# A change to a kernel

A Trainium2 kernel in raw Bass for eight cores. Each change is traced through the code before it is run; then its result is given, and at the end why.

## The inputs

From the reference program:

~~~python
D_MODEL = 1024
BATCH = 1
SEQ = 256
DEPTH = 1
MIX_WIDTH = D_MODEL
ATT_HEADS = 8
ATT_HEAD_DIM = 64
IDX_HEADS = 8
IDX_DIM = 64
TOPK_MAX = 256
RET_HEADS = 4
RET_QK_DIM = 128
RET_V_DIM = 128
ROPE_THETA = 10000.0
Q_BLOCK = 128
RET_CHUNK = 128
PEER_HEADS = 8
PEER_NKEYS = 128
PEER_KEY_DIM = 256
PEER_HALF = PEER_KEY_DIM // 2
PEER_TOPK = 16
N_EXPERTS = PEER_NKEYS * PEER_NKEYS
N_MOD = 6
EPS = 1e-6
IN_SPLITS = (ATT_HEADS * ATT_HEAD_DIM, ATT_HEADS * ATT_HEAD_DIM, ATT_HEADS * ATT_HEAD_DIM,
             IDX_HEADS * IDX_DIM, IDX_DIM, IDX_HEADS,
             RET_HEADS * RET_QK_DIM, RET_HEADS * RET_QK_DIM, RET_HEADS * RET_V_DIM, RET_HEADS * RET_V_DIM)
IN_COLS = (3 * ATT_HEADS * ATT_HEAD_DIM + IDX_HEADS * IDX_DIM + IDX_DIM + IDX_HEADS
           + 2 * RET_HEADS * RET_QK_DIM + 2 * RET_HEADS * RET_V_DIM)
kernel_name = "hymba_dsa_retnet_peer_adaln"
_drawn_inputs = setup_inputs
def setup_inputs(seed: int = 0) -> dict:
    key = jax.random.key(seed)
    ks = jax.random.split(key, 13)
    f = jnp.float32
    d = D_MODEL
    nrm = jax.random.normal
    return {
        "x": nrm(ks[0], (BATCH, SEQ, d), f),
        "c": nrm(ks[1], (BATCH, d), f),
        "w_ada": nrm(ks[2], (DEPTH, d, N_MOD * d), f) * (0.5 * d ** -0.5),
        "b_ada": 0.01 * nrm(ks[3], (DEPTH, N_MOD * d), f),
        "norm_mix_g": 1.0 + 0.01 * nrm(ks[4], (DEPTH, d), f),
        "w_in": nrm(ks[5], (DEPTH, d, IN_COLS), f) * d ** -0.5,
        "w_out": nrm(ks[6], (DEPTH, MIX_WIDTH, d), f) * MIX_WIDTH ** -0.5,
        "norm_ffn_g": 1.0 + 0.01 * nrm(ks[7], (DEPTH, d), f),
        "w_pq": nrm(ks[8], (DEPTH, d, PEER_HEADS * PEER_KEY_DIM), f) * d ** -0.5,
        "sub_keys": nrm(ks[9], (DEPTH, PEER_HEADS, 2, PEER_NKEYS, PEER_HALF), f) * PEER_HALF ** -0.5,
        "u_emb": nrm(ks[10], (DEPTH, N_EXPERTS, d), f) * d ** -0.5,
        "v_emb": nrm(ks[11], (DEPTH, N_EXPERTS, d), f) * PEER_HEADS ** -0.5,
        "norm_final_g": 1.0 + 0.01 * nrm(ks[12], (d,), f),
    }
def setup_inputs(seed=0):
    import zlib
    import numpy as np
    out = dict(_drawn_inputs(seed))
    spreads = {}
    factors = {'b_ada': 4.701, 'norm_mix_g': 8.0, 'norm_ffn_g': 26.604, 'norm_final_g': 33.309}
    for name, (base, spread) in spreads.items():
        noise = np.random.default_rng([zlib.crc32(name.encode()), seed]).standard_normal(out[name].shape)
        drawn = base * np.exp(spread * noise) if base else spread * noise
        out[name] = __import__('jax').numpy.asarray(drawn.astype(out[name].dtype))
    for name, factor in factors.items():
        out[name] = (out[name] * factor).astype(out[name].dtype)
    return out
~~~

## The kernel

This version passes the check below. Parts that the changes do not touch are left out, as marked.

~~~python
from contextlib import ExitStack
import numpy as np
import concourse.bass as bass
from concourse import mybir
F32 = mybir.dt.float32
U32 = mybir.dt.uint32
ALU = mybir.AluOpType
ACT = mybir.ActivationFunctionType
AX_X = mybir.AxisListType.X
CORES = 8
P = 128
D = 1024
KC = D // P
T = 256
TC = T // P
TO = T // CORES
TE = T + TO
G = P // TO
DQ = D // G
ATT_H, ATT_D = 8, 64
RET_H, RET_D = 4, 128
TOPK = min(256, T // 4)
PEER_H, NKEYS, PTOP = 8, 128, 16
QUADS = PEER_H // G
N_EXPERTS = NKEYS * NKEYS
N_MOD = 6
SH_M, SC_M, GT_M, SH_F, SC_F, GT_F = range(N_MOD)
EPS = 1e-6
NEG = -1.0e30
TAKEN = -3.0e38
UNIT = 2048
PITCH = UNIT + 64
RING = 14
LHS_RING = 4
W_IN = ("qi", "ka", "qa", "va", "kr", "qr", "vr", "gr")
ROW_MODS = (GT_M, SC_F, SH_F)
STREAM = (("mod", SC_M), ("mod", SH_M), ("in", "qi"), ("in", "ka"), ("modT", GT_M), ("in", "qa"), ("in", "va"),
          ("in", "kr"), ("modT", SC_F), ("in", "qr"), ("in", "vr"), ("modT", SH_F), ("in", "gr"), ("out", 0), ("pq", 0),
          ("pq", 1), ("gate", GT_F))
UNITS_OF = {"mod": 4, "modT": 4, "in": 2, "out": 4, "pq": 4, "gate": 2}
FIRST_UNIT = {}
USER = []
# ... lines 43 to 46 left out
        USER.append((_pe, sum(u[0] == _pe for u in USER) + 1))
N_UNITS = len(USER)
PE_UNITS = sum(u[0] for u in USER)
N_GATHERS = QUADS * PTOP
TAIL = N_UNITS + N_GATHERS
TAIL_K = KC // 2
EIDS_AT = (0, PTOP // 2, PTOP)
FFN_GAIN_ROW = N_MOD * G
FIN_GAIN_ROW = FFN_GAIN_ROW + G
N_ROWS = FIN_GAIN_ROW + G
OWN = dict(c=(0, 8), half=(8, 10), quarter=(10, 14), row=(14, 15), token_of=(15, 16), token=(16, 17), decay=(17, 18),
           row_of_chunk=(18, 20))
OWN_W = 20
TAB = dict(att=(0, 128), ret=(128, 384))
TAB_W = 384
OWN_TAB = dict(att=(0, 64), ret=(64, 192))
KIWI = ATT_D + ATT_H
def build(nc, own_in, xT, stream, gate_whole, gate_halves, keys_in, rows_in, cols_in, kiwi_in, tables, experts, out):
    with ExitStack() as ctx:
        def sb(name, *dims, dt=F32):
            return ctx.enter_context(nc.sbuf_tensor(name, [P, *dims], dt))
        def sem(name):
            return ctx.enter_context(nc.semaphore(name))
        ring = [sb(f"ring{s}", UNIT) for s in range(RING)]
# ... lines 71 to 73 left out
        ident, same_token = sb("ident", P), sb("same_token", P)
# ... lines 75 to 77 left out
        rows = sb("rows", DQ)
# ... lines 79 to 81 left out
        c_col, c_tmp, c_row = sb("c_col", KC), sb("c_tmp", KC), sb("c_row", D)
# ... lines 83 to 85 left out
        mod = sb("mod", N_MOD, DQ)
        gains = sb("gains", 2, DQ)
        mix_scale, mix_shift = sb("mix_scale", KC), sb("mix_shift", KC)
        x_own = sb("x_own", DQ)
        shared_w = 6400
        shared = sb("shared", shared_w)
        top = [0]
        def part(*dims, again=False):
            if again:
                top[0] = 0
            n = int(np.prod(dims))
            at = top[0]
            top[0] += n
            assert top[0] <= shared_w, top[0]
            v = shared[:, at:at + n]
            if len(dims) == 2:
                v = v.rearrange("p (a b) -> p a b", a=dims[0])
            return v
# ... lines 104 to 113 left out
        gained, out_row = u_prod[:, DQ:2 * DQ], u_prod[:, 2 * DQ:3 * DQ]
# ... lines 115 to 123 left out
        row_max, row_sum = sb("row_max", QUADS), sb("row_sum", QUADS)
        mixT = sb("mixT", KC, TO)
        inner, innerT = sb("inner", T), sb("innerT", TC, P)
        gate, centred, ret, sq_junk = sb("gate", P), sb("centred", P), sb("ret", P), sb("sq_junk", P)
        g_mean, g_var = sb("g_mean", 1), sb("g_var", 1)
        x1, hf, hfT, wide_junk = sb("x1", DQ), sb("hf", DQ), sb("hfT", 2, P), sb("wide_junk", DQ)
        ss, rs, eps = sb("ss", 1), sb("rs", 1), sb("eps", 1)
        val = sb("val", QUADS * 2, PTOP)
        idx, idx_f = sb("idx", QUADS * 2, PTOP, dt=U32), sb("idx_f", QUADS * 2, PTOP)
        cval, cpos, cpos_8 = sb("cval", QUADS, PTOP), sb("cpos", QUADS, PTOP, dt=U32), sb("cpos_8", 8, dt=U32)
        rank, rank_f = sb("rank", QUADS * 2, PTOP, dt=U32), sb("rank_f", QUADS * 2, PTOP)
        pick_key = sb("pick_key", QUADS * 2, PTOP)
        eid = sb("eid", N_GATHERS, dt=U32)
# ... lines 137 to 140 left out
        ps = ctx.enter_context(nc.psum_tensor("ps", [P, 8, 512], F32))
        def owned(name):
            return own[:, OWN[name][0]:OWN[name][1]]
        def tb(name):
            return tab[:, TAB[name][0]:TAB[name][1]]
        def own_tb(name):
            return own_tab[:, OWN_TAB[name][0]:OWN_TAB[name][1]]
        iota = key_at[:, 0:PTOP]
        def unit(n):
            return ring[n % RING]
        def tail_block(k):
            at = k - TAIL_K
            return unit(TAIL + at // 2)[:, D * (at % 2):D * (at % 2) + D]
        def made(part):
            return units_used, USER[FIRST_UNIT[part] + UNITS_OF[part[0]] - 1][1]
        def used(n):
            pe, count = USER[n] if n < N_UNITS else (True, PE_UNITS + n - N_UNITS + 1)
            return units_used if pe else mod_units_used, count
        MEAN, GAINS, C_ROW, X_OWN, OWN_ROWS = 7, 2, (0, 1), 3, 0
        MOD = {SC_M: 6, SH_M: 5, GT_M: 0, SC_F: 1, SH_F: 3, GT_F: 4}
        MODT = {SC_M: 3, SH_M: 4}
        KI_RAW, WI, KI, KIT = 7, 6, 4, 4
        Q = {"qi": 5, "qa": 6, "qr": 6}
        QT = {"qi": 3, "qa": 6, "qr": 6}
        KEYS = (0, 1)
        KT = {"ka": (4, 3), "kr": (5, 4)}
        VALUES = (2, 7)
        INDEX, ISC, LOGITS, PROBT, ATT = 7, 5, 5, 4, 3
        INNER, INNERT, GR, RET, RETT = 3, 4, 5, 6, 4
        MIXED, SUMS, HFT, QRYT, SCORE = 5, 6, 4, 7, 3
        QRY = (2, 6)
        SPREAD, EXPERTS = (0, 1), 5
        own_loaded, x_loaded = sem("own_loaded"), sem("x_loaded")
        counted, ident_ready, token_rows_ready = sem("counted"), sem("ident_ready"), sem("token_rows_ready")
        distance_ready, decay_exp = sem("distance_ready"), sem("decay_exp")
        x_own_ready, x_own_copied = sem("x_own_ready"), sem("x_own_copied")
        own_tab_ready, own_tab_copied = sem("own_tab_ready"), sem("own_tab_copied")
        rows_cleared, rows_loaded, cols_loaded = sem("rows_cleared"), sem("rows_loaded"), sem("cols_loaded")
        kiwi_loaded, tab_loaded = sem("kiwi_loaded"), sem("tab_loaded")
        keys_loaded = sem("keys_loaded")
        slot_loaded = [sem(f"slot_loaded{s}") for s in range(RING)]
        gathered = [sem(f"gathered{s}") for s in range(RING)]
        tail_loaded = [sem(f"tail_loaded{k}") for k in range(TAIL_K, KC)]
        last_loaded = sem("last_loaded")
        units_used, mod_units_used = sem("units_used"), sem("mod_units_used")
        v_chain, s_chain = sem("v_chain"), sem("s_chain")
        c_exp, c_ready, means_ready = sem("c_exp"), sem("c_ready"), sem("mean_w_ready")
        squared, mean_ready, eps_ready, root_ready = (sem("squared"), sem("mean_ready"), sem("eps_ready"),
                                                      sem("root_ready"))
        gains_ready, gains_copied = sem("gains_ready"), sem("gains_copied")
        mod_ready, mod_copied, modT_ready = sem("mod_ready"), sem("mod_copied"), sem("modT_ready")
        gate_ready = sem("gate_ready")
        affine_ready, h_even, h_odd = sem("affine_ready"), sem("h_even"), sem("h_odd")
        ki_raw_ready, ki_raw_copied, c_spread, c_row_copied = (sem("ki_raw_ready"), sem("ki_raw_copied"), sem("c_spread"),
                                                               sem("c_row_copied"))
        mod_col_ready = sem("mod_col_ready")
        ki_ready, ki_rotated, wi_ready, wi_copied = sem("ki_ready"), sem("ki_rotated"), sem("wi_ready"), sem("wi_copied")
        q_rotated = {w: sem(f"{w}_rotated") for w in ("qi", "qa", "qr")}
# ... lines 199 to 213 left out
        x1_squares, x1_sums, x1_root = sem("x1_squares"), sem("x1_sums"), sem("x1_root")
        hf_ready, hfT_ready, hfT_copied = sem("hf_ready"), sem("hfT_ready"), sem("hfT_copied")
        qry_copied, qryT_ready, qryT_copied, score_copied = (sem("qry_copied"), sem("qryT_ready"), sem("qryT_copied"),
                                                             sem("score_copied"))
        scored = sem("scored")
        spread_ready, spread_copied = sem("spread_ready"), sem("spread_copied")
        eid_ready, gate_low, gate_exp = sem("eid_ready"), sem("gate_low"), sem("gate_exp")
        dot_ready, gelu_ready, lhs_ready = sem("dot_ready"), sem("gelu_ready"), sem("lhs_ready")
        x2_squares, x2_sums, x2_root = sem("x2_squares"), sem("x2_sums"), sem("x2_root")
        x2_scale, out_ready, out_scaled, stored = sem("x2_scale"), sem("out_ready"), sem("out_scaled"), sem("stored")
        def gather_landed(e, j):
            e.wait_ge(gathered[j % RING], 16 * (j // RING + 1))
        block = ctx.enter_context(nc.Block())
        @block.sync
        def _(sp):
            sp.dma_start(own[:], own_in).then_inc(own_loaded, 16)
            for n in range(N_UNITS):
                if n >= RING:
                    sp.wait_ge(*used(n - RING))
                if n == FIRST_UNIT["in", "qi"]:
                    sp.dma_start(tab[:], tables).then_inc(tab_loaded, 16)
                sp.dma_start(unit(n)[:], stream[n, :, 0:UNIT]).then_inc(slot_loaded[n % RING], 16)
            sp.wait_ge(out_ready, 1)
            sp.dma_start(out[:, 0:P], out_row[:, 0:P]).then_inc(stored, 16)
            sp.wait_ge(stored, 32)
        @block.gpsimd
        def _(pool):
            pool.iota(key_at[:], [[1, T]], base=0, channel_multiplier=0, allow_small_or_imprecise_dtypes=True
                      ).then_inc(counted, 1)
            pool.iota(token_at[:], [[0, G], [1, TO]], base=0, channel_multiplier=0, allow_small_or_imprecise_dtypes=True
                      ).then_inc(counted, 1)
            pool.memset(rows[:], 0.0).then_inc(rows_cleared, 1)
            pool.dma_start(in_cols[:], cols_in).then_inc(cols_loaded, 16)
            pool.wait_ge(rows_cleared, 1)
            pool.dma_start(rows[0:N_ROWS, :], rows_in).then_inc(rows_loaded, 16)
            pool.dma_start(kiwi[:], kiwi_in).then_inc(kiwi_loaded, 16)
            for j in range(N_GATHERS):
                n = N_UNITS + j
                if j in EIDS_AT:
                    pool.wait_ge(eid_ready, EIDS_AT.index(j) + 1)
                pool.wait_ge(*used(n - RING))
                pool.indirect_dma_start(out=unit(n)[:], out_offset=None, in_=experts,
                                        in_offset=bass.IndirectOffsetOnAxis(ap=eid[:, j:j + 1], axis=0)
                                        ).then_inc(gathered[j % RING], 16)
            for k in range(TAIL_K, KC - 1):
                if k % 2 == 0:
                    pool.wait_ge(*used(TAIL + (k - TAIL_K) // 2 - RING))
                pool.dma_start(tail_block(k), gate_whole[k - TAIL_K]).then_inc(tail_loaded[k - TAIL_K], 16)
            for half, landed in enumerate((tail_loaded[-1], last_loaded)):
                pool.dma_start(tail_block(KC - 1)[:, D // 2 * half:D // 2 * half + D // 2], gate_halves[half]
                               ).then_inc(landed, 16)
        @block.scalar
        def _(e):
            def copy(to, source, done):
                e.activation(to, source, ACT.Copy).then_inc(done, 1)
            e.dma_start(h[:], xT).then_inc(x_loaded, 16)
            e.wait_ge(own_loaded, 16)
            e.activation(c_tmp[:], owned("c"), ACT.Exp, scale=-1.0).then_inc(c_exp, 1)
# ... lines 272 to 276 left out
            for i in range(2):
                half = slice(i * KC // 2, (i + 1) * KC // 2)
                e.activation(squares[:, half, :], h[:, half, :], ACT.Square).then_inc(squared, 1)
            e.wait_ge(x_own_ready, 1)
            copy(x_own[:], ps[:, X_OWN, 0:DQ], x_own_copied)
# ... lines 282 to 298 left out
            copy(kiT[:], ps[:, KIT, 0:T], kiT_copied)
            def copy_keys(w, to):
                for c in range(TC):
                    e.wait_ge(kT_ready[w], c + 1)
                    copy(to[:, :, P * c:P * c + P], ps[:, KT[w][c], :].rearrange("p (g s) -> p g s", g=4), kT_copied[w])
            def copy_values(w, to):
                e.wait_ge(*made(("in", w)))
                for c in range(TC):
                    copy(to[:, c, :], ps[:, VALUES[c], :], v_copied[w])
# ... lines 308 to 323 left out
            e.wait_ge(*made(("in", "gr")))
            e.dma_start(keys, keys_in).then_inc(keys_loaded, 16)
            e.activation(gate[:], ps[:, GR, 0:P], ACT.Exp, scale=-1.0).then_inc(gr_exp, 1)
            e.wait_ge(g_eps, 1)
# ... lines 328 to 333 left out
            e.wait_ge(x1_sums, 1)
            e.activation(rs[:], ps[:, SUMS, 0:1], ACT.Sqrt, bias=eps[:]).then_inc(x1_root, 1)
            e.wait_ge(hfT_ready, 1)
            copy(hfT[:], ps[:, HFT, 0:T].rearrange("p (i t) -> p i t", i=2), hfT_copied)
# ... lines 338 to 340 left out
            for q in range(QUADS):
# ... lines 342 to 344 left out
                copy(qryT[:, q, :], ps[:, QRYT, 2 * P * q:2 * P * q + 2 * P], qryT_copied)
                e.wait_ge(scored, q + 1)
                copy(score[:, 2 * q:2 * q + 2, :],
                     ps[:, SCORE, 2 * NKEYS * q:2 * NKEYS * q + 2 * NKEYS].rearrange("p (w n) -> p w n", w=2), score_copied)
# ... lines 349 to 356 left out
            e.preload_act_table(ACT.Sqrt)
            e.wait_ge(x2_sums, 1)
            e.activation(rs[:], ps[:, SUMS, 0:1], ACT.Sqrt, bias=eps[:]).then_inc(x2_root, 1)
            e.wait_ge(x2_scale, 1)
            e.activation(out_row[:, P:DQ], gained[:, P:DQ], ACT.Copy, scale=rs[:]).then_inc(out_scaled, 1)
            e.wait_ge(out_scaled, 1)
            e.dma_start(out[:, P:DQ], out_row[:, P:DQ]).then_inc(stored, 16)
        @block.vector
        def _(e):
            steps = [0]
            def link(ins):
                steps[0] += 1
                ins.then_inc(v_chain, 1)
                e.wait_ge(v_chain, steps[0])
# ... lines 371 to 373 left out
            e.wait_ge(counted, 2)
            e.tensor_scalar(ident[:], key_at[:, 0:P], owned("row"), None, ALU.is_equal).then_inc(ident_ready, 1)
            e.tensor_scalar(distance[:], key_at[:], owned("token"), None, ALU.subtract).then_inc(distance_ready, 1)
            link(e.tensor_scalar(same_token[:], token_at[:], owned("token_of"), None, ALU.is_equal))
# ... lines 378 to 382 left out
                e.tensor_scalar(spread_w[:, dq, :], same_token[:], owned("quarter")[:, dq:dq + 1], None, ALU.mult)
# ... lines 384 to 394 left out
            def mod_columns(m):
                return ps[:, MODT[m], 0:2 * P].rearrange("p (i g t) -> p g i t", i=2, g=G)[:, :, :, 0]
            def by_quarter(columns):
                return columns.rearrange("p (g i) -> p g i", g=G)
# ... lines 399 to 405 left out
            for k in range(1, KC, 2):
                e.tensor_scalar(h[:, k, :], h[:, k, :], mix_scale[:, k:k + 1], mix_shift[:, k:k + 1], ALU.mult,
                                ALU.add).then_inc(h_odd, 1)
            def rotate(out, source, cos_sin, n, w, done, count=1):
                a = rot_a[:, 0:2 * n * w].rearrange("p (n z w) -> p n z w", n=n, z=2)
                b = rot_b[:, 0:2 * n * w].rearrange("p (n z w) -> p n z w", n=n, z=2)
                cos = cos_sin[:, None, None, 0:w].to_broadcast([P, n, 2, w])
                sin = cos_sin[:, None, None, w:2 * w].to_broadcast([P, n, 2, w])
                e.tensor_tensor(a, source, cos, ALU.mult)
                link(e.tensor_tensor(b, source, sin, ALU.mult))
                e.tensor_tensor(out[:, :, 0, :], a[:, :, 0, :], b[:, :, 1, :], ALU.subtract)
                e.tensor_tensor(out[:, :, 1, :], b[:, :, 0, :], a[:, :, 1, :], ALU.add).then_inc(done, 1)
                e.wait_ge(done, count)
            def pairs(v, n, w):
                return v.rearrange("p (n z w) -> p n z w", n=n, z=2)
            def row_modulation(i):
                for k in range(KC):
                    n = FIRST_UNIT["modT", ROW_MODS[i]] + k // 2
                    if k % 2 == 0:
                        e.wait_ge(slot_loaded[n % RING], 16 * (n // RING + 1))
                    w = unit(n)[:, D * (k % 2):D * (k % 2) + D]
                    last = e.tensor_tensor_reduce(w, w, c_row[:], 1.0, 0.0, ALU.mult, ALU.add, mod_col[:, i, k:k + 1])
                    if k % 2:
                        last.then_inc(mod_units_used, 1)
                e.wait_ge(*used(n))
                e.tensor_tensor(mod_col[:, i, :], mod_col[:, i, :], in_cols[:, 1 + i, :], ALU.add).then_inc(mod_col_ready, 1)
            e.wait_ge(c_row_copied, 1)
            e.wait_ge(tab_loaded, 16)
# ... lines 434 to 441 left out
            def rotate_query(w):
                e.wait_ge(*made(("in", w)))
                n = P // RET_D if w == "qr" else P // ATT_D
                rotate(pairs(q_rot[w][:], n, 64 // n), pairs(ps[:, Q[w], 0:P], n, 64 // n),
                       own_tb("ret" if w == "qr" else "att"), n, 64 // n, q_rotated[w])
            def place_query(w):
                e.wait_ge(qT_ready[w], 1)
                source = ps[:, QT[w], 0:P].rearrange("p (g t) -> p g t", g=G)
                e.tensor_tensor(q_diag[w][:], source[:, :, None, :].to_broadcast([P, G, 2, TO]),
                                owned("half")[:, None, :, None].to_broadcast([P, G, 2, TO]),
                                ALU.mult).then_inc(q_placed[w], 1)
            def rotate_keys(w, n, width):
                e.wait_ge(*made(("in", w)))
                for c in range(TC):
                    table = tb("att" if w == "ka" else "ret")
                    rotate(pairs(rot_key[:, c, :], n, width), pairs(ps[:, KEYS[c], :], n, width),
                           table[:, 2 * width * c:2 * width * c + 2 * width], n, width, k_rotated[w], c + 1)
# ... lines 459 to 503 left out
            link(e.tensor_tensor_reduce(sq_junk[:], centred[:], centred[:], 1.0 / RET_D, 0.0, ALU.mult, ALU.add, g_var[:]))
            e.tensor_scalar(g_var[:], g_var[:], EPS, None, ALU.add).then_inc(g_eps, 1)
            e.wait_ge(g_root, 1)
            link(e.reciprocal(g_var[:], g_var[:]))
            e.scalar_tensor_tensor(out=ret[:], in0=centred[:], scalar=g_var[:], in1=gate[:], op0=ALU.mult,
                                   op1=ALU.mult).then_inc(ret_ready, 1)
            e.wait_ge(gains_copied, 1)
            e.wait_ge(mod_copied, 5)
            link(e.scalar_tensor_tensor(out=mod[:, SC_F, :], in0=mod[:, SC_F, :], scalar=1.0, in1=gains[:, 0, :],
                                        op0=ALU.add, op1=ALU.mult))
            def add_and_square(source, gate_of, base, to, done):
                link(e.tensor_tensor(to, source, gate_of, ALU.mult))
                link(e.tensor_tensor(to, to, base, ALU.add))
                e.tensor_tensor_reduce(wide_junk[:], to, to, 1.0 / D, 0.0, ALU.mult, ALU.add, ss[:]).then_inc(done, 1)
            e.wait_ge(x_own_copied, 1)
            e.wait_ge(mod_copied, 5)
            e.wait_ge(*made(("out", 0)))
            add_and_square(ps[:, MIXED, 0:DQ], mod[:, GT_M, :], x_own[:], x1[:], x1_squares)
            e.wait_ge(x1_root, 1)
            link(e.reciprocal(rs[:], rs[:]))
            link(e.scalar_tensor_tensor(out=hf[:], in0=x1[:], scalar=rs[:], in1=mod[:, SC_F, :], op0=ALU.mult,
                                        op1=ALU.mult))
            e.tensor_tensor(hf[:], hf[:], mod[:, SH_F, :], ALU.add).then_inc(hf_ready, 1)
            def first8(values, indices, source):
                link(e.max(values[:, 0:8], source))
                return e.max_index(indices[:, 0:8], values[:, 0:8], source)
            def next8(values, indices, source):
                link(e.match_replace(source, values[:, 0:8], source, TAKEN))
                link(e.max(values[:, 8:16], source))
                return e.max_index(indices[:, 8:16], values[:, 8:16], source)
            def add_pairs(q, n, out):
                link(e.tensor_tensor(out.rearrange("p (a b) -> p a b", a=n),
                                     val[:, 2 * q, 0:n, None].to_broadcast([P, n, n]),
                                     val[:, 2 * q + 1, None, 0:n].to_broadcast([P, n, n]), ALU.add))
# ... lines 538 to 578 left out
            def weigh(j):
                e.wait_ge(gelu_ready, j + 1)
                if j >= LHS_RING:
                    e.wait_ge(*used(N_UNITS + j - LHS_RING))
                e.tensor_scalar(lhs[j % LHS_RING][:], same_token[:, 0:TO], gelus[:, j:j + 1], gates[:, j:j + 1], ALU.mult,
                                ALU.mult).then_inc(lhs_ready, 1)
# ... lines 585 to 590 left out
                e.tensor_tensor_reduce(u_prod, unit(n)[:, 0:D], h_spread, 1.0, 0.0, ALU.mult, ALU.add,
                                       dots[:, j:j + 1]).then_inc(dot_ready, 1)
                weigh(j)
            expert_sum = u_prod[:, 0:DQ]
            e.wait_ge(*used(N_UNITS + N_GATHERS - 1))
            link(e.tensor_copy(expert_sum, ps[:, EXPERTS, 0:DQ]))
            e.wait_ge(gate_ready, 1)
            add_and_square(ps[:, MOD[GT_F], 0:DQ], expert_sum, x1[:], hf[:], x2_squares)
            link(e.tensor_tensor(gained, hf[:], gains[:, 1, :], ALU.mult))
            e.wait_ge(x2_root, 1)
            e.reciprocal(rs[:], rs[:]).then_inc(x2_scale, 1)
            e.wait_ge(x2_scale, 1)
            e.tensor_scalar(out_row[:, 0:P], gained[:, 0:P], rs[:], None, ALU.mult).then_inc(out_ready, 1)
        @block.tensor
        def _(e):
            def loaded(n):
                e.wait_ge(slot_loaded[n % RING], 16 * (n // RING + 1))
            def quarter(g):
                return slice(TO * g, TO * g + TO)
            def spread_row(at, row):
                for dq in range(G):
                    last = e.matmul(ps[quarter(dq), GAINS, at:at + DQ], ident[:, row + dq:row + dq + 1].to_broadcast([P, TO]),
                                    rows[:], start=True, stop=True)
                return last
# ... lines 615 to 624 left out
                        last.then_inc(units_used, 1)
                for dq in range(G):
                    last = e.matmul(ps[quarter(dq), MOD[m], 0:DQ],
                                    ident[:, G * m + dq:G * m + dq + 1].to_broadcast([P, TO]), rows[:], start=False,
                                    stop=True)
                last.then_inc(mod_ready, 1)
            def gate_product(k, dq, w, **flags):
                return e.matmul(ps[quarter(dq), MOD[GT_F], 0:DQ], c_col[:, k:k + 1].to_broadcast([P, TO]), w, **flags)
            def open_gate():
                for k in range(TAIL_K):
                    n = FIRST_UNIT["gate", GT_F] + k // 2
                    if k % 2 == 0:
                        loaded(n)
                    for dq in range(G):
                        first = D * (k % 2) + DQ * dq
                        last = gate_product(k, dq, unit(n)[:, first:first + DQ], start=(k == 0), stop=False)
                    if k % 2:
                        last.then_inc(units_used, 1)
                for dq in range(G):
                    e.matmul(ps[quarter(dq), MOD[GT_F], 0:DQ],
                             ident[:, G * GT_F + dq:G * GT_F + dq + 1].to_broadcast([P, TO]), rows[:], start=False,
                             stop=False)
            def gate_block(k):
                e.wait_ge(tail_loaded[k - TAIL_K], 16)
                for dq in range(G):
                    if k == KC - 1 and dq == G // 2:
                        e.wait_ge(last_loaded, 16)
                    last = gate_product(k, dq, tail_block(k)[:, DQ * dq:DQ * dq + DQ], start=False, stop=(k == KC - 1))
                return last
            def own(k):
                return h[:, k, T:TE]
            def input_unit(w, k):
                n = FIRST_UNIT["in", w] + 2 * k // KC
                if k % (KC // 2) == 0:
                    loaded(n)
                at = 512 * (k % (KC // 2))
                return unit(n)[:, at:at + 512]
            def project_own(w, bank):
                for k in range(KC):
                    block_w = input_unit(w, k)
                    for g in range(G):
                        last = e.matmul(ps[quarter(g), bank, 0:P], own(k), block_w[:, P * g:P * g + P], start=(k == 0),
                                        stop=(k == KC - 1))
                    if k % (KC // 2) == KC // 2 - 1:
                        last.then_inc(units_used, 1)
            def project_all(w, banks, among=None):
                for k in range(KC):
                    block_w = input_unit(w, k)
                    for c in range(TC):
                        last = e.matmul(ps[:, banks[c], :], h[:, k, P * c:P * c + P], block_w, start=(k == 0),
                                        stop=(k == KC - 1))
                    if k % (KC // 2) == KC // 2 - 1:
                        last.then_inc(units_used, 1)
                    if among and k == KC // 2:
                        among()
            def turn(bank, at, source):
                return e.transpose(ps[:, bank, at:at + P], source, ident[:])
            def spread_columns(columns, width, out):
                for k in range(KC):
                    last = e.matmul(out(k), columns[:, k:k + 1].to_broadcast([P, width]), ident[:], start=True, stop=True)
                return last
            e.wait_ge(ident_ready, 1)
            e.wait_ge(c_ready, 1)
            spread_columns(c_col, P, lambda k: ps[:, C_ROW[k // 4], P * (k % 4):P * (k % 4) + P]).then_inc(c_spread, 1)
            e.wait_ge(x_loaded, 16)
            for k in range(KC):
# ... lines 691 to 702 left out
            for i, m in enumerate((SC_M, SH_M)):
                e.wait_ge(mod_copied, i + 1)
                turn(MODT[m], 0, mod[:, m, 0:P])
                turn(MODT[m], P, mod[:, m, P:2 * P]).then_inc(modT_ready, 1)
            e.wait_ge(tab_loaded, 16)
            e.wait_ge(token_rows_ready, 1)
# ... lines 709 to 731 left out
            def turn_index():
                e.wait_ge(ki_rotated, TC)
                for c in range(TC):
                    last = turn(KIT, P * c, ki2[:, c, :])
                last.then_inc(kiT_ready, 1)
                e.wait_ge(q_rotated["qi"], 1)
                turn(QT["qi"], 0, q_rot["qi"][:]).then_inc(qT_ready["qi"], 1)
            project_all("ka", KEYS, turn_index)
            def head_scores(w, bank, key_of, done):
                for g in range(G):
                    half = slice(2 * TO * (g % 2), 2 * TO * (g % 2) + 2 * TO)
                    last = e.matmul(ps[half, bank, T * (g // 2):T * (g // 2) + T],
                                    q_diag[w][:, g].rearrange("p e t -> p (e t)"), key_of(g), start=True, stop=True)
                last.then_inc(done, 1)
            e.wait_ge(kiT_copied, 1)
            e.wait_ge(q_placed["qi"], 1)
# ... lines 748 to 754 left out
            def turn_keys(w):
                for c in range(TC):
                    e.wait_ge(k_rotated[w], c + 1)
                    for g in range(4):
                        last = turn(KT[w][c], P * g, rot_key[:, c, P * g:P * g + P])
                    last.then_inc(kT_ready[w], 1)
# ... lines 761 to 784 left out
            def turn_retention():
                turn_keys("kr")
                e.wait_ge(q_rotated["qr"], 1)
                turn(QT["qr"], 0, q_rot["qr"][:]).then_inc(qT_ready["qr"], 1)
# ... lines 789 to 813 left out
            for k in range(KC):
# ... lines 815 to 823 left out
                if k % 2:
                    last.then_inc(units_used, 1)
            def sum_quarters(squares_of, done):
                e.wait_ge(squares_of, 1)
                e.matmul(ps[:, SUMS, 0:1], same_token[:], ss[:], start=True, stop=True).then_inc(done, 1)
            sum_quarters(x1_squares, x1_sums)
            e.wait_ge(hf_ready, 1)
# ... lines 831 to 838 left out
            for q in range(QUADS):
# ... lines 840 to 855 left out
                for w in range(2):
                    for g in range(G):
                        at = NKEYS * (2 * q + w)
                        last = e.matmul(ps[quarter(g), SCORE, at:at + NKEYS],
                                        qryT[:, q, P * w + TO * g:P * w + TO * g + TO], keys[:, 2 * (2 * g + q) + w, :],
                                        start=True, stop=True)
                last.then_inc(scored, 1)
            e.wait_ge(mod_copied, 4)
            open_gate()
            for j in range(N_GATHERS):
                n = N_UNITS + j
                if j == N_GATHERS - 1:
                    gate_block(TAIL_K)
                gather_landed(e, j)
                e.wait_ge(lhs_ready, j + 1)
                for dq in range(G):
                    first = D + DQ * dq
                    last = e.matmul(ps[quarter(dq), EXPERTS, 0:DQ], lhs[j % LHS_RING][:], unit(n)[:, first:first + DQ],
                                    start=(j == 0), stop=(j == N_GATHERS - 1))
                last.then_inc(units_used, 1)
            for k in range(TAIL_K + 1, KC):
                last = gate_block(k)
            last.then_inc(gate_ready, 1)
            sum_quarters(x2_squares, x2_sums)
def _tables():
    t = np.arange(T, dtype=np.float32)
    att = (1.0 / (np.float32(10000.0) ** (np.arange(0, ATT_D, 2, dtype=np.float32) / ATT_D))).astype(np.float32)
    ret = (1.0 / (np.float32(10000.0) ** np.linspace(0.0, 1.0, RET_D // 2, dtype=np.float32))).astype(np.float32)
    def cos_sin(inv):
        ang = t[:, None] * inv[None, :]
        return np.concatenate([np.cos(ang), np.sin(ang)], axis=1).astype(np.float32)
    def keys(cs):
        return cs.reshape(TC, P, -1).transpose(1, 0, 2).reshape(P, -1)
    cs_att, cs_ret = cos_sin(att), cos_sin(ret)
    log_g = np.log(1.0 - 2.0 ** (-5.0 - np.arange(RET_H, dtype=np.float64)))
    p = np.arange(P)
    same = [p[:, None] // 64 == np.arange(2)[None, :], p[:, None] // TO == np.arange(G)[None, :], p[:, None], p[:, None] % TO]
    out = []
    for core in range(CORES):
        first = TO * core
        out.append(np.concatenate([*same, first + p[:, None] % TO, -log_g[p // TO, None],
                                   p[:, None] + P * np.arange(TC)[None, :] - first], axis=1).astype(np.float32))
    return out, np.concatenate([keys(cs_att), keys(cs_ret)], axis=1)
def kernel(x, c, w_ada, b_ada, norm_mix_g, w_in, w_out, norm_ffn_g, w_pq, sub_keys, u_emb, v_emb, norm_final_g):
    import concourse.bacc as bacc
    from concourse.bass_utils import run_bass_kernel_spmd as run
    x, c, w_ada, b_ada, norm_mix_g, w_in, w_out, norm_ffn_g, w_pq, sub_keys, u_emb, v_emb, norm_final_g = (
        np.asarray(a) for a in (x, c, w_ada, b_ada, norm_mix_g, w_in, w_out, norm_ffn_g, w_pq, sub_keys,
                                u_emb, v_emb, norm_final_g))
    def columns(v):
        return v.reshape(-1, P).T
    def units(w, per):
        return w.reshape(-1, per, P, w.shape[1]).transpose(0, 2, 1, 3).reshape(-1, P, UNIT)
    at = dict(qa=0, ka=512, va=1024, qi=1536, ki=2048, wi=2112, qr=2120, kr=2632, vr=3144, gr=3656)
    source = {("mod", m): units(w_ada[0][:, m * D:m * D + D], 2) for m in (SC_M, SH_M)}
    source.update({("modT", m): units(w_ada[0][:, m * D:m * D + D].T, 2) for m in ROW_MODS})
    source.update({("in", w): units(w_in[0][:, at[w]:at[w] + 512], 4) for w in W_IN})
    w_gate = w_ada[0][:, GT_F * D:GT_F * D + D]
# ... lines 914 to 916 left out
    source.update({("pq", q): units(by_quad[:, :, q].reshape(D, D), 2) for q in range(QUADS)})
    def pitched(w):
        return np.pad(w, [(0, 0)] * (w.ndim - 1) + [(0, PITCH - UNIT)])
    kiwi_cols = list(range(at["ki"], at["ki"] + ATT_D)) + [at["wi"] + G * a + g for g in range(G) for a in range(QUADS)]
    xT = x[0].reshape(T, KC, P).transpose(2, 1, 0)
    own_columns, tables = _tables()
    common = {
        "tables": tables,
        "stream": pitched(np.concatenate([source[part] for part in STREAM])),
        "gate_whole": w_gate[TAIL_K * P:(KC - 1) * P].reshape(-1, P, D),
        "gate_halves": w_gate[(KC - 1) * P:].reshape(P, 2, D // 2).transpose(1, 0, 2),
        "keys_in": sub_keys[0].reshape(2 * PEER_H, NKEYS, P).transpose(2, 0, 1),
        "rows_in": np.concatenate([b_ada[0], norm_ffn_g[0], norm_final_g]).reshape(N_ROWS, DQ),
        "cols_in": np.stack([columns(norm_mix_g[0])] + [columns(b_ada[0][m * D:m * D + D]) for m in ROW_MODS], axis=1),
        "kiwi_in": w_in[0][:, kiwi_cols].reshape(KC, P, KIWI).transpose(1, 0, 2),
        "experts": np.concatenate([u_emb[0], v_emb[0]], axis=1),
    }
    common = {name: np.ascontiguousarray(a) for name, a in common.items()}
    maps = []
    for core in range(CORES):
        mine = slice(TO * core, TO * core + TO)
        maps.append({
            **common,
            "xT": np.ascontiguousarray(np.concatenate([xT, xT[:, :, mine]], axis=2)),
            "own_in": np.ascontiguousarray(np.concatenate([columns(c[0]), own_columns[core]], axis=1)),
        })
    nc = bacc.Bacc("TRN2", target_bir_lowering=False, num_devices=1)
    names = ("own_in", "xT", "stream", "gate_whole", "gate_halves", "keys_in", "rows_in", "cols_in", "kiwi_in", "tables", "experts")
    args = [nc.dram_tensor(n, maps[0][n].shape, F32, kind="ExternalInput").ap() for n in names]
    args.append(nc.dram_tensor("out", (P, DQ), F32, kind="ExternalOutput").ap())
    build(nc, *args)
    r = run(nc, maps, core_ids=list(range(CORES)))
    y = [np.asarray(r.results[core]["out"]).reshape(G, TO, DQ).transpose(1, 0, 2).reshape(TO, D) for core in range(CORES)]
    return np.concatenate(y).reshape(1, T, D)
~~~

## The check

Each version is built for the chip and then run in the instruction-level simulator with its race detector on. The run must end, and the outputs must be finite and agree with the reference within bounds. A version can fail by a data race, a semaphore race, a deadlock, NaN or inf, wrong values, a read of memory that it has not written, or a refusal by the build. The simulator fills memory that was never written with NaN and refuses most reads of bytes that still belong to an earlier tile.

## Change 1, to the kernel above

~~~diff
--- before.py
+++ after.py
@@ -50,6 +50,10 @@
 N_GATHERS = QUADS * PTOP
 TAIL = N_UNITS + N_GATHERS
 TAIL_K = KC // 2
+AHEAD = 4
+EARLY = 160
+LATE = DQ - EARLY
+N_EARLY = KC - TAIL_K
 EIDS_AT = (0, PTOP // 2, PTOP)
 FFN_GAIN_ROW = N_MOD * G
 FIN_GAIN_ROW = FFN_GAIN_ROW + G
@@ -61,7 +65,7 @@
 TAB_W = 384
 OWN_TAB = dict(att=(0, 64), ret=(64, 192))
 KIWI = ATT_D + ATT_H
-def build(nc, own_in, xT, stream, gate_whole, gate_halves, keys_in, rows_in, cols_in, kiwi_in, tables, experts, out):
+def build(nc, own_in, xT, stream, gate_early, gate_late, keys_in, rows_in, cols_in, kiwi_in, tables, experts, out):
     with ExitStack() as ctx:
         def sb(name, *dims, dt=F32):
             return ctx.enter_context(nc.sbuf_tensor(name, [P, *dims], dt))
@@ -127,6 +131,7 @@
         gate, centred, ret, sq_junk = sb("gate", P), sb("centred", P), sb("ret", P), sb("sq_junk", P)
         g_mean, g_var = sb("g_mean", 1), sb("g_var", 1)
         x1, hf, hfT, wide_junk = sb("x1", DQ), sb("hf", DQ), sb("hfT", 2, P), sb("wide_junk", DQ)
+        ss_late = sb("ss_late", 1)
         ss, rs, eps = sb("ss", 1), sb("rs", 1), sb("eps", 1)
         val = sb("val", QUADS * 2, PTOP)
         idx, idx_f = sb("idx", QUADS * 2, PTOP, dt=U32), sb("idx_f", QUADS * 2, PTOP)
@@ -148,9 +153,13 @@
         iota = key_at[:, 0:PTOP]
         def unit(n):
             return ring[n % RING]
-        def tail_block(k):
-            at = k - TAIL_K
-            return unit(TAIL + at // 2)[:, D * (at % 2):D * (at % 2) + D]
+        h_row = h[:].rearrange("p k t -> p (k t)")
+        def early_piece(i):
+            if i < N_EARLY - 1:
+                return unit(TAIL)[:, G * EARLY * i:G * EARLY * i + G * EARLY]
+            return h_row[:, 0:G * EARLY]
+        def late_pieces(i0, i1):
+            return h_row[:, G * (EARLY + LATE * i0):G * (EARLY + LATE * i1)]
         def made(part):
             return units_used, USER[FIRST_UNIT[part] + UNITS_OF[part[0]] - 1][1]
         def used(n):
@@ -170,6 +179,7 @@
         MIXED, SUMS, HFT, QRYT, SCORE = 5, 6, 4, 7, 3
         QRY = (2, 6)
         SPREAD, EXPERTS = (0, 1), 5
+        GATE_LATE = 7
         own_loaded, x_loaded = sem("own_loaded"), sem("x_loaded")
         counted, ident_ready, token_rows_ready = sem("counted"), sem("ident_ready"), sem("token_rows_ready")
         distance_ready, decay_exp = sem("distance_ready"), sem("decay_exp")
@@ -180,8 +190,8 @@
         keys_loaded = sem("keys_loaded")
         slot_loaded = [sem(f"slot_loaded{s}") for s in range(RING)]
         gathered = [sem(f"gathered{s}") for s in range(RING)]
-        tail_loaded = [sem(f"tail_loaded{k}") for k in range(TAIL_K, KC)]
-        last_loaded = sem("last_loaded")
+        early_loaded = [sem(f"early_loaded{i}") for i in range(N_EARLY)]
+        late_loaded, last_loaded = sem("late_loaded"), sem("last_loaded")
         units_used, mod_units_used = sem("units_used"), sem("mod_units_used")
         v_chain, s_chain = sem("v_chain"), sem("s_chain")
         c_exp, c_ready, means_ready = sem("c_exp"), sem("c_ready"), sem("mean_w_ready")
@@ -189,7 +199,7 @@
                                                       sem("root_ready"))
         gains_ready, gains_copied = sem("gains_ready"), sem("gains_copied")
         mod_ready, mod_copied, modT_ready = sem("mod_ready"), sem("mod_copied"), sem("modT_ready")
-        gate_ready = sem("gate_ready")
+        gate_early_ready, gate_late_ready = sem("gate_early_ready"), sem("gate_late_ready")
         affine_ready, h_even, h_odd = sem("affine_ready"), sem("h_even"), sem("h_odd")
         ki_raw_ready, ki_raw_copied, c_spread, c_row_copied = (sem("ki_raw_ready"), sem("ki_raw_copied"), sem("c_spread"),
                                                                sem("c_row_copied"))
@@ -219,7 +229,8 @@
         spread_ready, spread_copied = sem("spread_ready"), sem("spread_copied")
         eid_ready, gate_low, gate_exp = sem("eid_ready"), sem("gate_low"), sem("gate_exp")
         dot_ready, gelu_ready, lhs_ready = sem("dot_ready"), sem("gelu_ready"), sem("lhs_ready")
-        x2_squares, x2_sums, x2_root = sem("x2_squares"), sem("x2_sums"), sem("x2_root")
+        x2_early_squares, x2_late_squares = sem("x2_early_squares"), sem("x2_late_squares")
+        x2_sums, x2_root = sem("x2_sums"), sem("x2_root")
         x2_scale, out_ready, out_scaled, stored = sem("x2_scale"), sem("out_ready"), sem("out_scaled"), sem("stored")
         def gather_landed(e, j):
             e.wait_ge(gathered[j % RING], 16 * (j // RING + 1))
@@ -230,6 +241,8 @@
             for n in range(N_UNITS):
                 if n >= RING:
                     sp.wait_ge(*used(n - RING))
+                if n >= AHEAD:
+                    sp.wait_ge(slot_loaded[(n - AHEAD) % RING], 16 * ((n - AHEAD) // RING + 1))
                 if n == FIRST_UNIT["in", "qi"]:
                     sp.dma_start(tab[:], tables).then_inc(tab_loaded, 16)
                 sp.dma_start(unit(n)[:], stream[n, :, 0:UNIT]).then_inc(slot_loaded[n % RING], 16)
@@ -255,13 +268,12 @@
                 pool.indirect_dma_start(out=unit(n)[:], out_offset=None, in_=experts,
                                         in_offset=bass.IndirectOffsetOnAxis(ap=eid[:, j:j + 1], axis=0)
                                         ).then_inc(gathered[j % RING], 16)
-            for k in range(TAIL_K, KC - 1):
-                if k % 2 == 0:
-                    pool.wait_ge(*used(TAIL + (k - TAIL_K) // 2 - RING))
-                pool.dma_start(tail_block(k), gate_whole[k - TAIL_K]).then_inc(tail_loaded[k - TAIL_K], 16)
-            for half, landed in enumerate((tail_loaded[-1], last_loaded)):
-                pool.dma_start(tail_block(KC - 1)[:, D // 2 * half:D // 2 * half + D // 2], gate_halves[half]
-                               ).then_inc(landed, 16)
+            pool.wait_ge(*used(TAIL - RING))
+            pool.wait_ge(scored, QUADS)
+            for i in range(N_EARLY):
+                pool.dma_start(early_piece(i), gate_early[i]).then_inc(early_loaded[i], 16)
+            pool.dma_start(late_pieces(0, N_EARLY - 1), gate_late[:, 0:G * LATE * (N_EARLY - 1)]).then_inc(late_loaded, 16)
+            pool.dma_start(late_pieces(N_EARLY - 1, N_EARLY), gate_late[:, G * LATE * (N_EARLY - 1):]).then_inc(last_loaded, 16)
         @block.scalar
         def _(e):
             def copy(to, source, done):
@@ -511,14 +523,15 @@
             e.wait_ge(mod_copied, 5)
             link(e.scalar_tensor_tensor(out=mod[:, SC_F, :], in0=mod[:, SC_F, :], scalar=1.0, in1=gains[:, 0, :],
                                         op0=ALU.add, op1=ALU.mult))
-            def add_and_square(source, gate_of, base, to, done):
+            def add_and_square(source, gate_of, base, to, squares_to, done):
                 link(e.tensor_tensor(to, source, gate_of, ALU.mult))
                 link(e.tensor_tensor(to, to, base, ALU.add))
-                e.tensor_tensor_reduce(wide_junk[:], to, to, 1.0 / D, 0.0, ALU.mult, ALU.add, ss[:]).then_inc(done, 1)
+                e.tensor_tensor_reduce(wide_junk[:, 0:to.shape[-1]], to, to, 1.0 / D, 0.0, ALU.mult, ALU.add,
+                                       squares_to[:]).then_inc(done, 1)
             e.wait_ge(x_own_copied, 1)
             e.wait_ge(mod_copied, 5)
             e.wait_ge(*made(("out", 0)))
-            add_and_square(ps[:, MIXED, 0:DQ], mod[:, GT_M, :], x_own[:], x1[:], x1_squares)
+            add_and_square(ps[:, MIXED, 0:DQ], mod[:, GT_M, :], x_own[:], x1[:], ss, x1_squares)
             e.wait_ge(x1_root, 1)
             link(e.reciprocal(rs[:], rs[:]))
             link(e.scalar_tensor_tensor(out=hf[:], in0=x1[:], scalar=rs[:], in1=mod[:, SC_F, :], op0=ALU.mult,
@@ -594,9 +607,13 @@
             expert_sum = u_prod[:, 0:DQ]
             e.wait_ge(*used(N_UNITS + N_GATHERS - 1))
             link(e.tensor_copy(expert_sum, ps[:, EXPERTS, 0:DQ]))
-            e.wait_ge(gate_ready, 1)
-            add_and_square(ps[:, MOD[GT_F], 0:DQ], expert_sum, x1[:], hf[:], x2_squares)
-            link(e.tensor_tensor(gained, hf[:], gains[:, 1, :], ALU.mult))
+            for columns, gate_made, gate_sums, squares_to, done in (
+                    (slice(0, EARLY), gate_early_ready, ps[:, MOD[GT_F], 0:EARLY], ss, x2_early_squares),
+                    (slice(EARLY, DQ), gate_late_ready, ps[:, GATE_LATE, 0:LATE], ss_late, x2_late_squares)):
+                e.wait_ge(gate_made, 1)
+                add_and_square(gate_sums, expert_sum[:, columns], x1[:, columns], hf[:, columns], squares_to,
+                               done)
+                link(e.tensor_tensor(gained[:, columns], hf[:, columns], gains[:, 1, columns], ALU.mult))
             e.wait_ge(x2_root, 1)
             e.reciprocal(rs[:], rs[:]).then_inc(x2_scale, 1)
             e.wait_ge(x2_scale, 1)
@@ -628,8 +645,14 @@
                                     ident[:, G * m + dq:G * m + dq + 1].to_broadcast([P, TO]), rows[:], start=False,
                                     stop=True)
                 last.then_inc(mod_ready, 1)
-            def gate_product(k, dq, w, **flags):
-                return e.matmul(ps[quarter(dq), MOD[GT_F], 0:DQ], c_col[:, k:k + 1].to_broadcast([P, TO]), w, **flags)
+            def gate_product(row, dq, early, late, **flags):
+                row = row.to_broadcast([P, TO])
+                last = None
+                if early is not None:
+                    last = e.matmul(ps[quarter(dq), MOD[GT_F], 0:EARLY], row, early, **flags)
+                if late is not None:
+                    last = e.matmul(ps[quarter(dq), GATE_LATE, 0:LATE], row, late, **flags)
+                return last
             def open_gate():
                 for k in range(TAIL_K):
                     n = FIRST_UNIT["gate", GT_F] + k // 2
@@ -637,19 +660,25 @@
                         loaded(n)
                     for dq in range(G):
                         first = D * (k % 2) + DQ * dq
-                        last = gate_product(k, dq, unit(n)[:, first:first + DQ], start=(k == 0), stop=False)
+                        last = gate_product(c_col[:, k:k + 1], dq, unit(n)[:, first:first + EARLY],
+                                            unit(n)[:, first + EARLY:first + DQ], start=(k == 0), stop=False)
                     if k % 2:
                         last.then_inc(units_used, 1)
                 for dq in range(G):
-                    e.matmul(ps[quarter(dq), MOD[GT_F], 0:DQ],
-                             ident[:, G * GT_F + dq:G * GT_F + dq + 1].to_broadcast([P, TO]), rows[:], start=False,
-                             stop=False)
-            def gate_block(k):
-                e.wait_ge(tail_loaded[k - TAIL_K], 16)
+                    row = G * GT_F + dq
+                    gate_product(ident[:, row:row + 1], dq, rows[:, 0:EARLY], rows[:, EARLY:DQ], start=False, stop=False)
+            def gate_early_piece(i):
+                e.wait_ge(early_loaded[i], 16)
                 for dq in range(G):
-                    if k == KC - 1 and dq == G // 2:
-                        e.wait_ge(last_loaded, 16)
-                    last = gate_product(k, dq, tail_block(k)[:, DQ * dq:DQ * dq + DQ], start=False, stop=(k == KC - 1))
+                    last = gate_product(c_col[:, TAIL_K + i:TAIL_K + i + 1], dq,
+                                        early_piece(i)[:, EARLY * dq:EARLY * dq + EARLY], None, start=False,
+                                        stop=(i == N_EARLY - 1))
+                return last
+            def gate_late_piece(i):
+                for dq in range(G):
+                    last = gate_product(c_col[:, TAIL_K + i:TAIL_K + i + 1], dq, None,
+                                        late_pieces(i, i + 1)[:, LATE * dq:LATE * dq + LATE], start=False,
+                                        stop=(i == N_EARLY - 1))
                 return last
             def own(k):
                 return h[:, k, T:TE]
@@ -865,7 +894,7 @@
             for j in range(N_GATHERS):
                 n = N_UNITS + j
                 if j == N_GATHERS - 1:
-                    gate_block(TAIL_K)
+                    gate_early_piece(0)
                 gather_landed(e, j)
                 e.wait_ge(lhs_ready, j + 1)
                 for dq in range(G):
@@ -873,10 +902,18 @@
                     last = e.matmul(ps[quarter(dq), EXPERTS, 0:DQ], lhs[j % LHS_RING][:], unit(n)[:, first:first + DQ],
                                     start=(j == 0), stop=(j == N_GATHERS - 1))
                 last.then_inc(units_used, 1)
-            for k in range(TAIL_K + 1, KC):
-                last = gate_block(k)
-            last.then_inc(gate_ready, 1)
-            sum_quarters(x2_squares, x2_sums)
+            for i in range(1, N_EARLY):
+                last = gate_early_piece(i)
+            last.then_inc(gate_early_ready, 1)
+            e.wait_ge(late_loaded, 16)
+            for i in range(N_EARLY - 1):
+                gate_late_piece(i)
+            e.wait_ge(last_loaded, 16)
+            gate_late_piece(N_EARLY - 1).then_inc(gate_late_ready, 1)
+            e.wait_ge(x2_early_squares, 1)
+            e.matmul(ps[:, SUMS, 0:1], same_token[:], ss[:], start=True, stop=False)
+            e.wait_ge(x2_late_squares, 1)
+            e.matmul(ps[:, SUMS, 0:1], same_token[:], ss_late[:], start=False, stop=True).then_inc(x2_sums, 1)
 def _tables():
     t = np.arange(T, dtype=np.float32)
     att = (1.0 / (np.float32(10000.0) ** (np.arange(0, ATT_D, 2, dtype=np.float32) / ATT_D))).astype(np.float32)
@@ -920,11 +957,12 @@
     kiwi_cols = list(range(at["ki"], at["ki"] + ATT_D)) + [at["wi"] + G * a + g for g in range(G) for a in range(QUADS)]
     xT = x[0].reshape(T, KC, P).transpose(2, 1, 0)
     own_columns, tables = _tables()
+    gate_tail = w_gate[TAIL_K * P:].reshape(N_EARLY, P, G, DQ)
     common = {
         "tables": tables,
         "stream": pitched(np.concatenate([source[part] for part in STREAM])),
-        "gate_whole": w_gate[TAIL_K * P:(KC - 1) * P].reshape(-1, P, D),
-        "gate_halves": w_gate[(KC - 1) * P:].reshape(P, 2, D // 2).transpose(1, 0, 2),
+        "gate_early": gate_tail[..., 0:EARLY].reshape(N_EARLY, P, G * EARLY),
+        "gate_late": gate_tail[..., EARLY:].transpose(1, 0, 2, 3).reshape(P, N_EARLY * G * LATE),
         "keys_in": sub_keys[0].reshape(2 * PEER_H, NKEYS, P).transpose(2, 0, 1),
         "rows_in": np.concatenate([b_ada[0], norm_ffn_g[0], norm_final_g]).reshape(N_ROWS, DQ),
         "cols_in": np.stack([columns(norm_mix_g[0])] + [columns(b_ada[0][m * D:m * D + D]) for m in ROW_MODS], axis=1),
@@ -941,7 +979,7 @@
             "own_in": np.ascontiguousarray(np.concatenate([columns(c[0]), own_columns[core]], axis=1)),
         })
     nc = bacc.Bacc("TRN2", target_bir_lowering=False, num_devices=1)
-    names = ("own_in", "xT", "stream", "gate_whole", "gate_halves", "keys_in", "rows_in", "cols_in", "kiwi_in", "tables", "experts")
+    names = ("own_in", "xT", "stream", "gate_early", "gate_late", "keys_in", "rows_in", "cols_in", "kiwi_in", "tables", "experts")
     args = [nc.dram_tensor(n, maps[0][n].shape, F32, kind="ExternalInput").ap() for n in names]
     args.append(nc.dram_tensor("out", (P, DQ), F32, kind="ExternalOutput").ap())
     build(nc, *args)
~~~

### Trace

1. Hunks in order.
 - Constants: AHEAD=4, EARLY=160, LATE=96, N_EARLY=4. The `build` arguments are renamed.
 - `ss_late` is added, one column.
 - `tail_block` gives way to `early_piece` (slot of unit TAIL, plus `h_row`) and `late_pieces` (`h_row`).
 - GATE_LATE is PSUM bank 7.
 - Semaphores: `early_loaded` ×4, `late_loaded`, `last_loaded`, two gate semaphores, two squares semaphores.
 - SP gains a wait on `slot_loaded` of n-4.
 - Pool gets new tail DMAs behind `used(TAIL - RING)` and `scored`.
 - Vector: `add_and_square` takes `squares_to`, and the finish is split at column 160.
 - PE: `gate_product`, `open_gate`, early and late pieces, a two-step SUMS.
 - Host: `gate_early`, `gate_late`, names.

2. SP throttle. Units: mod 8, modT 12, in 16, out 4, pq 8, gate 2, so N_UNITS=50 and TAIL=82. At n=4 SP waits `slot_loaded[0]` ≥16; at n=18 slot 0 ≥32 (unit 14); at n=49 unit 45, slot 3, ≥64. Can another increment meet this wait? The next DMA that raises that semaphore, if there is one, is that of unit n+10, issued later by this same queue, so the count holds only the increments of units up to n-4. Every awaited DMA was issued earlier and needs nothing further from SP, so no cycle forms.

3. Tail slot. unit(82) is slot 12, whose last occupant is unit 68, gather j=18. `pool.wait_ge(*used(TAIL - RING))` waits for `units_used` at PE_UNITS+19, raised by the PE matmuls of j=18. Those wait `lhs_ready` ≥19, and Vector's `weigh(18)` follows its own read of that unit through `dot_ready` and `gelu_ready`. Both readers are finished. Three early pieces fill 3×640=1920 of 2048 columns.

4. Does Pool block PE? PE waits `early_loaded[0]` just before gather 31's matmuls. Pool issues gather 31 after use of gather 17, then needs use of gather 18 and `scored` ≥2. Both precede PE's wait in PE order. It closes.

5. `h_row` extent. `own(k)` reads columns T:TE, and normalization addresses `h[:, k, :]`, so h spans KC×TE = 8×288 = 2304 columns (its declaration is among the left-out lines). Early piece 3 takes 0..640; late pieces take 640..2176. They are disjoint and in bounds.

6. Is h still read when Pool overwrites it? The last visible h reader is the PE projection of "gr"; "pq" comes later and belongs to `hfT`. A possible alias is `keys`, whose DMA is issued after `made(("in", "gr"))`, an order that suits reuse of h. Its PE readers are the score matmuls, and the last of each round raises `scored`; Pool waits `scored` ≥ QUADS=2. The Trainium skill's TensorE page says matmuls complete in program order, so that count covers all earlier h and keys reads. `h_spread` is defined in left-out lines; an alias of it with h cannot be tested, and no printed line shows one.

7. Bank 7. The last prior use is QRYT, 256 columns per q, read by Scalar's `copy(qryT[:, q, :], ...)`. PE's score matmuls read `qryT`, and `open_gate` follows both of them in PE order. The wait on `qryT_copied` sits in left-out lines, but `qryT` is that copy's product, needed before scoring. INDEX, VALUES, KI_RAW and MEAN are earlier phases. Nothing after scoring names bank 7.

8. Accumulation. In `open_gate`, k=0 starts both banks 4 and 7 in each of four quadrants. Later products and bias rows use start=False. The PSUM page says a start clears the bits of the bank and the quadrants written; each quadrant's single start is its first matmul in that bank. Banks 4 and 7 do not disturb one another, and EXPERTS is bank 5. For dq=3, k=3, `first`=1024+768=1792: early 1792..1952, late 1952..2048. Complete.

9. Pieces against host data. Early i uses c_col column 4+i and row block 4+i, reshaped (P, 4×160); dq reads 160·dq. Late is ordered (P, i, dq, 96); DMA one moves 1152 columns into three pieces, DMA two the last 384. PE waits `late_loaded` before i=0..2 and `last_loaded` before i=3. Each DMA has its own semaphore. Names and argument order match.

10. Can PE write a bank while Vector reads it? Vector's first read of bank 4 waits `gate_early_ready`, on the last bank-4 matmul; later PE work goes to 7 and 6. Its bank-7 read waits `gate_late_ready`, on the last late matmul. Bank 5 is read after gather 31's `used`. No bank is shared.

11. Vector split. Each half: product, add, square, then `gained`. PSUM supplies only one input. `hf`, `x1`, `expert_sum` and `gains` are sliced alike, and `to.shape[-1]` gives 160 then 96. `wide_junk` is rewritten by the late half: is that write ordered? The early square is followed by a linked `gained` multiply and two more links before the late square. The skill calls the Vector queue strict FIFO, so the awaited later instructions cover the earlier one. `ss` was last read by the x1 SUMS matmul, passed through `x1_sums` and `x1_root`, on which Vector waited.

12. SUMS. PE waits early squares, starts bank 6 column 0 with `ss`, waits late squares, and adds `ss_late` with start=False. The bit set by the first makes the second accumulate. Both halves carry 1/D, so their sum is the full mean square. Scalar reads bank 6 after `x2_sums`. Could PE's wait for early squares stall Vector? All gate products are already issued, so Vector can proceed.

13. End of chain. `gained` is complete in both halves before Vector waits `x2_root`; `out_row` then follows as before. `gate_ready`, `tail_loaded` and `x2_squares` have no remaining printed use. `ss_late` adds four bytes of data per partition; three more semaphores are net new.

14. Weighing. No printed line leads to a failure. The riskiest access is the DMA into `h_row`, closed by `pool.wait_ge(scored, QUADS)` for the readers that can be seen; the remaining doubt is an alias in left-out definitions. A pass is expected.

Verdict before the run: it passes the check (chance of passing: 86 in 100).

### Result

The version passed the check.

## Why change 1 passed

A near version failed with a data race:

~~~text
PsumBankConflict: PSUM bank conflict (core 0): PE WRITE(ps) and the earlier DVE READ(ps) both use PSUM bank 4, partitions 0-31, and nothing orders them: the earlier instruction is DVE instruction #321 and engine PE is only synchronized with DVE instructions through #319.
Prior Instruction I-1057 : DVE TensorTensor wait:S[gate_early_ready]>=1 out=[dt.float32@hf_set:[[256, 128], [1, 160]]] in=[dt.float32@ps_set+2048:[[4096, 128], [1, 160]], dt.float32@shared_set+1024:[[6400, 128], [1, 160]]] op=AluOpType.mult  update:S[v_chain]++1
[cut]
~~~

From that version to this one:

~~~diff
--- before.py
+++ after.py
@@ -180,4 +180,5 @@
         QRY = (2, 6)
         SPREAD, EXPERTS = (0, 1), 5
+        GATE_LATE = 7
         own_loaded, x_loaded = sem("own_loaded"), sem("x_loaded")
         counted, ident_ready, token_rows_ready = sem("counted"), sem("ident_ready"), sem("token_rows_ready")
@@ -607,9 +608,9 @@
             e.wait_ge(*used(N_UNITS + N_GATHERS - 1))
             link(e.tensor_copy(expert_sum, ps[:, EXPERTS, 0:DQ]))
-            for columns, gate_made, squares_to, done in (
-                    (slice(0, EARLY), gate_early_ready, ss, x2_early_squares),
-                    (slice(EARLY, DQ), gate_late_ready, ss_late, x2_late_squares)):
+            for columns, gate_made, gate_sums, squares_to, done in (
+                    (slice(0, EARLY), gate_early_ready, ps[:, MOD[GT_F], 0:EARLY], ss, x2_early_squares),
+                    (slice(EARLY, DQ), gate_late_ready, ps[:, GATE_LATE, 0:LATE], ss_late, x2_late_squares)):
                 e.wait_ge(gate_made, 1)
-                add_and_square(ps[:, MOD[GT_F], columns], expert_sum[:, columns], x1[:, columns], hf[:, columns], squares_to,
+                add_and_square(gate_sums, expert_sum[:, columns], x1[:, columns], hf[:, columns], squares_to,
                                done)
                 link(e.tensor_tensor(gained[:, columns], hf[:, columns], gains[:, 1, columns], ALU.mult))
@@ -645,6 +646,12 @@
                                     stop=True)
                 last.then_inc(mod_ready, 1)
-            def gate_product(k, dq, w, **flags):
-                return e.matmul(ps[quarter(dq), MOD[GT_F], 0:DQ], c_col[:, k:k + 1].to_broadcast([P, TO]), w, **flags)
+            def gate_product(row, dq, early, late, **flags):
+                row = row.to_broadcast([P, TO])
+                last = None
+                if early is not None:
+                    last = e.matmul(ps[quarter(dq), MOD[GT_F], 0:EARLY], row, early, **flags)
+                if late is not None:
+                    last = e.matmul(ps[quarter(dq), GATE_LATE, 0:LATE], row, late, **flags)
+                return last
             def open_gate():
                 for k in range(TAIL_K):
@@ -654,24 +661,23 @@
                     for dq in range(G):
                         first = D * (k % 2) + DQ * dq
-                        last = gate_product(k, dq, unit(n)[:, first:first + DQ], start=(k == 0), stop=False)
+                        last = gate_product(c_col[:, k:k + 1], dq, unit(n)[:, first:first + EARLY],
+                                            unit(n)[:, first + EARLY:first + DQ], start=(k == 0), stop=False)
                     if k % 2:
                         last.then_inc(units_used, 1)
                 for dq in range(G):
-                    e.matmul(ps[quarter(dq), MOD[GT_F], 0:DQ],
-                             ident[:, G * GT_F + dq:G * GT_F + dq + 1].to_broadcast([P, TO]), rows[:], start=False,
-                             stop=False)
+                    row = G * GT_F + dq
+                    gate_product(ident[:, row:row + 1], dq, rows[:, 0:EARLY], rows[:, EARLY:DQ], start=False, stop=False)
             def gate_early_piece(i):
                 e.wait_ge(early_loaded[i], 16)
                 for dq in range(G):
-                    last = e.matmul(ps[quarter(dq), MOD[GT_F], 0:EARLY],
-                                    c_col[:, TAIL_K + i:TAIL_K + i + 1].to_broadcast([P, TO]),
-                                    early_piece(i)[:, EARLY * dq:EARLY * dq + EARLY], start=False, stop=(i == N_EARLY - 1))
+                    last = gate_product(c_col[:, TAIL_K + i:TAIL_K + i + 1], dq,
+                                        early_piece(i)[:, EARLY * dq:EARLY * dq + EARLY], None, start=False,
+                                        stop=(i == N_EARLY - 1))
                 return last
             def gate_late_piece(i):
                 for dq in range(G):
-                    last = e.matmul(ps[quarter(dq), MOD[GT_F], EARLY:DQ],
-                                    c_col[:, TAIL_K + i:TAIL_K + i + 1].to_broadcast([P, TO]),
-                                    late_pieces(i, i + 1)[:, LATE * dq:LATE * dq + LATE], start=False,
-                                    stop=(i == N_EARLY - 1))
+                    last = gate_product(c_col[:, TAIL_K + i:TAIL_K + i + 1], dq, None,
+                                        late_pieces(i, i + 1)[:, LATE * dq:LATE * dq + LATE], start=False,
+                                        stop=(i == N_EARLY - 1))
                 return last
             def own(k):
~~~

The fragile place is Vector's early product, which reads the early gate sums while PE still multiplies the late pieces. `GATE_LATE = 7` keeps it right: early sums sit in `MOD[GT_F]`, bank 4, and late sums in bank 7. After `gate_early_ready`, PE writes only bank 7 and then `SUMS`, bank 6. Vector reads bank 7 only after `gate_late_ready`.

In the near version both halves accumulated in bank 4. Its message names the DVE TensorTensor that waits on `gate_early_ready` and reads 160 columns from ps_set+2048 (4 × 512, bank 4), against a PE write to bank 4, partitions 0-31. The PE instruction is cut off, but after `gate_early_ready` the only PE writes to bank 4 are those of `gate_late_piece` to `EARLY:DQ`, and partitions 0-31 are its quarter 0. PE was synchronized only through DVE #319, and the read is #321. Disjoint columns do not help: the PSUM page puts the collision at bank and quadrant, which decides the case and agrees with the message.

The move needs the start too: `open_gate` now passes `start=(k == 0)` to both halves, so bank 7 opens its own accumulation group before the later `start=False` products.

The trace in hindsight. The forecast was right. Step 10 decided it: after the last early matmul PE goes only to banks 7 and 6, so Vector's bank-4 read meets no write. Step 8 supports it with one start per quadrant in each bank. Steps 5 to 7 leaned on left-out lines: the declaration of h, the aliases of `keys` and `h_spread`, and the wait on `qryT_copied`. The simulator pass shows no race or wrong value from them in that run; it does not show how the views are laid out, and a chip run is not run.

To carry over. When one accumulation is split so that another engine starts reading the first part while PE finishes the second, check that the parts lie in different PSUM banks or at least different quadrants, not just different columns, and that each bank gets its own start in every quadrant written.
